# A change to a kernel

A Trainium2 kernel in raw Bass. Each change is traced through the code before it is run; then its result is given, and at the end why.

## The inputs

From the reference program:

~~~python
D_MODEL = 1024
BATCH = 1
SEQ = 512
DEPTH = 2
N_EVEN = (DEPTH + 1) // 2
N_ODD = DEPTH // 2
Q_BLOCK = 128
RMS_EPS = 1e-6
NEG_INF = -1e30
FOX_HEADS = 8
FOX_HEAD_DIM = 64
FOX_WIDTH = FOX_HEADS * FOX_HEAD_DIM
FORGET_BIAS_MEAN = 3.0
MLA_HEADS = 8
MLA_NOPE_DIM = 64
MLA_ROPE_DIM = 32
MLA_V_DIM = 64
MLA_Q_RANK = 384
MLA_KV_RANK = 256
ROPE_THETA = 10000.0
EVEN_IN_WIDTH = 3 * FOX_WIDTH + FOX_HEADS + MLA_Q_RANK + MLA_KV_RANK + MLA_ROPE_DIM
EVEN_MIX_WIDTH = FOX_WIDTH + MLA_HEADS * MLA_V_DIM
DIFF_HEADS = 8
DIFF_HEAD_DIM = 64
DIFF_V_DIM = 2 * DIFF_HEAD_DIM
ODD_IN_WIDTH = 4 * DIFF_HEADS * DIFF_HEAD_DIM + DIFF_HEADS * DIFF_V_DIM
ODD_MIX_WIDTH = DIFF_HEADS * DIFF_V_DIM
D_FF = 2816
CONV_WIDTH = 3
DEPTH_2 = 1
N_MIXERS = 2
DN_HEAD_DIM = 128
DN_HEADS = D_MODEL // DN_HEAD_DIM
DN_WIDTH = DN_HEADS * DN_HEAD_DIM
DN_CONV = 4
DN_CHUNK = 64
DN_IN = 4 * DN_WIDTH + 2 * DN_HEADS
SWA_HEAD_DIM = 64
SWA_HEADS = D_MODEL // SWA_HEAD_DIM
WINDOW = 128
def setup_inputs(seed=0):
    out = dict(first_inputs(seed))
    for name, value in second_inputs(seed + 1).items():
        if name != "x":
            out[name + "_2"] = value
    return out
def setup_inputs(seed=0):
    import zlib
    import numpy as np
    out = dict(_drawn_inputs(seed))
    spreads = {}
    factors = {'odd_lambda_k1': 2.72,
     'ffn_conv_b': 3.096,
     'norm_mix_2': 6.371,
     'norm_mlp_2': 18.443,
     'norm_final_2': 8.071,
     'dn_norm_w_2': 23.086}
    for name, (base, spread) in spreads.items():
        noise = np.random.default_rng([zlib.crc32(name.encode()), seed]).standard_normal(out[name].shape)
        drawn = base * np.exp(spread * noise) if base else spread * noise
        out[name] = jnp.asarray(drawn.astype(out[name].dtype))
    for name, factor in factors.items():
        out[name] = (out[name] * factor).astype(out[name].dtype)
    return out
~~~

## The kernel

This version passes the check below. Parts that the changes do not touch are left out, as marked.

~~~python
from contextlib import ExitStack
import numpy as np
import concourse.bass as bass
import concourse.mybir as mybir
F32 = mybir.dt.float32
F32R = mybir.dt.float32r
LOG_EXP = "natural_log_exp_and_others"
ACT = mybir.ActivationFunctionType
ALU = mybir.AluOpType
AX = mybir.AxisListType
P = 128
SEQ, DM = 512, 1024
KT = DM // P
TT = SEQ // P
H = 8
# ... lines 16 to 72 left out
    def tick(self, name, event=None, by=1):
        s = self.sem(name)
        self.count[name] += by
        if event is not None:
            assert self.open is not None or self.again or event not in self.found, event
            self.found.setdefault(event, (name, self.count[name], 0))
            if self.open is not None:
                self.open.append((event, self.count[name]))
        return s, by
    def at(self, event, i=None):
        if self.known is None:
            return self.sem("first_build"), 1
        name, value, stride = self.known[event]
        if i is None:
            return self.sem(name), value
        return self.sem(name), i * stride + value
# ... lines 89 to 99 left out
        before, self.open = dict(self.count), []
# ... lines 101 to 110 left out
def build(nc, dram, known):
    ctx = ExitStack()
    with ctx:
        ev = Events(nc, ctx, known)
        tick, at = ev.tick, ev.at
# ... lines 116 to 136 left out
        sq = sb("sq", [P, 2, SEQ])
# ... lines 138 to 142 left out
        ident, ones, window = const[:, 0:P], const[:, P:2 * P], const[:, 2 * P:]
        eps = small[:, 60:61]
# ... lines 145 to 164 left out
        qkv, S, dconst, tok, lt, dec, attnBlk, kTok = stage([
            ("qkv", [P, 24, SEQ]), ("S", [P, H, P]), ("dconst", [P, 784]), ("tok", [P, 24, 32]),
            ("lt", [P, SEQ]), ("dec", [P, SEQ]), ("attnBlk", [P, 2, 8, P]), ("kTok", [P, 2, 8, P])])
# ... lines 168 to 170 left out
        rowsG, gl, gcB = sb("rowsG", [32, P]), sb("gl", [P, H, 8]), sb("gcB", [P, SEQ])
# ... lines 172 to 181 left out
        prefix, chunk_mask, firsts, eye, pick16 = (dconst[:, 0:P], dconst[:, P:2 * P], dconst[:, 320:384], dconst[:, 704:768],
                                                   dconst[0:16, 768:784])
        merges = [dconst[:, 384 + 64 * m:448 + 64 * m] for m in range(5)]
        key_size, tot = tok[:, 0, :], tok[:, 3, :]
        base_k, expo = (tok[:, 4 + 3 * m:7 + 3 * m, :].rearrange("p a b -> p (a b)").rearrange("p (q k n) -> p q k n", q=4, k=3)
                        for m in range(2))
        shift, minus_egc, lnss = (tok[:, m, :].rearrange("p (q n) -> p q n", q=4) for m in (10, 11, 18))
        gates_raw, gates_abs, gates_log = (tok[:, m:m + 2, :].rearrange("p a b -> p (a b)").rearrange("p (k n) -> p k n", k=8)
                                       for m in (12, 14, 16))
        coef, q_floor, o_sums, o_inv = tok[:, 19, 0:8], tok[:, 20, :], tok[:, 21, :], tok[:, 22, :]
        PT = y[:].rearrange("p (a j) n -> p a j n", a=2)
        bank = [ctx.enter_context(nc.psum_tensor(f"bank{b}", [P, 512], F32)) for b in range(8)]
        w_in = [sem(f"weights_loaded{s}") for s in range(2)]
        w_hi, w_split = sem("weights_hi"), sem("weights_split")
        mm_done, evac = sem("tile_done"), sem("tile_evacuated")
# ... lines 197 to 228 left out
        def part(a):
            return slice(64 * a, 64 * a + 64)
        def token_half(f):
            return slice(256 * f, 256 * f + 256)
        def chunk(n):
            return slice(64 * n, 64 * n + 64)
        def blocks(ap):
            return ap.rearrange("p (n i) -> p n i", n=8)
        def over_free(cols):
            return cols.unsqueeze(2).to_broadcast([P, 8, 64])
        def over_chunks(m):
            return m.unsqueeze(1).to_broadcast([P, 8, 64])
# ... lines 241 to 243 left out
        def key(p, e, n):
            return chunk_cols(p, n, 1 + e, 1)
        def query(p, e, n):
# ... lines 247 to 261 left out
        def home(l):
            w, j = l // 6, l % 6
            kind, e = j // 2, j % 2
            if kind == 2:
                return qkv[:, 16 + 2 * w:18 + 2 * w, :].rearrange("p t (n e i) -> p (t n) e i", n=4, e=2)[:, :, 1 - e]
            return quarters(w)[:, :, (1 + e, 3 * e)[kind]]
# ... lines 268 to 380 left out
        def _(pe):
            mm = nc.tensor.matmul
            def three(out, w, xv, first, last, swap=False, joined=False):
                (a, b), (c, d) = (xv, w) if swap else (w, xv)
                mm(out, a, c, start=first, stop=False, skip_group_check=joined)
                mm(out, a, d, start=False, stop=False, skip_group_check=joined)
                return mm(out, b, c, start=False, stop=last, skip_group_check=joined)
# ... lines 388 to 410 left out
            def first_two_units(tag, post, prev, name):
# ... lines 412 to 421 left out
                def high(s, k, cols):
                    for tl in range(2):
                        for part_ in w(s, k, tl):
                            mm(bank[2 * s + tl][:, cols], part_, hH[:, k, cols], start=fresh[s, tl], stop=False, skip_group_check=True)
                            fresh[s, tl] = False
                def low(s, k, cols, last=False):
                    for tl in range(2):
                        ins = mm(bank[2 * s + tl][:, cols], w(s, k, tl)[0], hL[:, k, cols], start=False, stop=last, skip_group_check=True)
# ... lines 430 to 457 left out
            def wide_sums_of_half(post, prev, f):
                cols = token_half(f)
                pe.wait_ge(*at(f"{prev}.ss6.{f}"))
                mm(bank[5 + f][:, cols], ones, ss[:, cols], start=True, stop=False, skip_group_check=True)
                pe.wait_ge(*at(f"{prev}.sq7.{f}"))
                mm(bank[5 + f][:, cols], ones, sq[:, 1, cols], start=False, stop=True, skip_group_check=True)\
                    .then_inc(*tick("sums_pe", f"{post}.sum{f}"))
            def sums_of_half(post, prev, f):
                pe.wait_ge(*at(f"{prev}.ss6.{f}"))
                for t in range(2 * f, 2 * f + 2):
                    mm(bank[7][:, t:t + 1], ss[:, t * P:(t + 1) * P], ones[:, 0:1], start=t == 2 * f, stop=False, skip_group_check=True)
                pe.wait_ge(*at(f"{prev}.sq7.{f}"))
                for t in range(2 * f, 2 * f + 2):
                    last = mm(bank[7][:, t:t + 1], sq[:, 1, t * P:(t + 1) * P], ones[:, 0:1],
# ... lines 472 to 502 left out
            def token_sums(tag, event, i=None):
                pe.wait_ge(*at(event, i))
                if tag in wide_sums:
                    mm(bank[6][:], ones, ss[:], start=True, stop=True).then_inc(*tick("sums_pe", f"{tag}.sum{KT - 1}"))
                    return
                for t in range(TT):
                    last = mm(bank[7][:, t:t + 1], ss[:, t * P:(t + 1) * P], ones[:, 0:1], start=True, stop=True)
# ... lines 510 to 574 left out
            def spread_tokens(b, col, blocks_=TT):
                for t in range(blocks_):
                    last = mm(bank[b][:, t * P:(t + 1) * P], stat[:, col + t:col + t + 1].to_broadcast([P, P]), ident,
# ... lines 578 to 584 left out
            def in_step(name, u, tl, k, b, aH=hH, aL=hL, event=None):
                s = (UNIT0[name] + u) % 2
                if value_unit(name, u):
                    t, half_bank = 2 * tl + k // 4, 256 * (k // 4)
                    for kk in range(2 * (k % 4), 2 * (k % 4) + 2):
                        c = slice(kk * 256, kk * 256 + 256)
                        last = three(bank[b][:, half_bank:half_bank + 256], (wH[s][:, c], wL[s][:, c]),
                                     (hH[:, kk, t * P:(t + 1) * P], hL[:, kk, t * P:(t + 1) * P]), kk == 0, kk == KT - 1, swap=True)
# ... lines 593 to 599 left out
            def pair_scores(m):
# ... lines 601 to 617 left out
                for e in range(2):
                    if g < 4:
                        q, k = qF[half(e), g, i * P:n], kF[half(e), g, 0:n]
                    else:
                        rows = slice(0, (96, P)[e])
                        q, k = qM[rows, 2 * (g - 4) + e, i * P:n], kM[rows, 2 * (g - 4) + e, 0:n]
                        if e:
                            pe.wait_ge(*at(f"pair.biased{m - 1}.1"))
                    mm(bank[2 + e][:, 0:n], q, k, start=True, stop=True).then_inc(*tick("pair_pe", f"pair.scores{m}.{e}"))
            def pair_turn(m):
                i = TT - 1 - m % 4
                for e in range(2):
# ... lines 630 to 634 left out
                    for j in range(i + 1):
                        last = nc.tensor.transpose(bank[4 + e][:, j * P:(j + 1) * P], pair_tile(e, i)[:, j * P:(j + 1) * P], ident)
                    last.then_inc(*tick("pair_pe", f"pair.turned{m}.{e}"))
            def pair_values(g):
# ... lines 639 to 642 left out
                for j in range(TT):
                    for e in range(2):
                        last = mm(bank[6][half(e), j * P:], (vF if g < 4 else vM)[:, j, head(g % 4, e)], PT[:, e, j, j * P:],
                                  start=j == 0, stop=j == TT - 1, skip_group_check=True)
                last.then_inc(*tick("pair_pe", f"pair.values{g}"))
            def rank_sum(what, squares):
# ... lines 649 to 651 left out
                mm(bank[7][:], ones, squares, start=True, stop=True).then_inc(*tick("sums_pe", f"{what}.sums"))
# ... lines 653 to 666 left out
            for n in range(3):
                mm(bank[6][:], sq[:, 0, 0:P], sq[:, 0, :], start=True, stop=True)
# ... lines 669 to 775 left out
            def diff_scores(h, i):
                n, t0 = P * (i + 1), TILE0["odd_in"]
                if i == TT - 1:
                    pe.wait_ge(evac, t0 + max(4, 2 * qk_unit(h) + 2))
# ... lines 780 to 783 left out
                for e in range(2):
                    last = mm(bank[2 + e][:, 0:n], qk[half(e), h % 2, 0, i * P:n], qk[half(e), h % 2, 1, 0:n], start=True, stop=True)
                last.then_inc(*tick("diff_pe", f"diff.scores{h}.{i}"))
            def diff_turn(h, i):
# ... lines 788 to 794 left out
                for j in range(i + 1):
                    last = nc.tensor.transpose(bank[4][:, j * P:(j + 1) * P], ptile(probO, h, 0, i)[:, j * P:(j + 1) * P], ident)
                last.then_inc(*tick("diff_pe", f"diff.turned{h}.{i}"))
            def diff_values(h, i):
# ... lines 799 to 803 left out
                for j in range(i + 1):
                    last = mm(bank[6 + h % 2][:, i * P:(i + 1) * P], PT[:, h % 2, j, i * P:(i + 1) * P], vO[:, j, h * P:(h + 1) * P],
                              start=j == 0, stop=j == i)
                last.then_inc(*tick("diff_pe", f"diff.values{h}.{i}"))
            def diff_back(h):
# ... lines 809 to 813 left out
                for t in range(TT):
                    last = nc.tensor.transpose(bank[5][:, t * P:(t + 1) * P], sq[:, h % 2, t * P:(t + 1) * P], ident)
# ... lines 816 to 842 left out
                in_step("odd_in", u, tl, k, 4 + tl if u == 2 else tl)
            begin = ([(0, tl, k) for tl in range(2) for k in range(6)] + [(1, 0, k) for k in range(6)]
                     + [(1, 1, k) for k in range(3)] + [(0, tl, k) for tl in range(2) for k in (6, 7)]
                     + [(1, 1, k) for k in range(3, 6)]
                     + [(1, tl, k) for tl in range(2) for k in (6, 7)])
            for t, (u, tl, k) in enumerate(begin):
                diff_events(12 * 16 + t)
                if k == 0:
                    if tl == 0:
                        pe.wait_ge(w_split, UNIT0["odd_out"] + u + 1)
                    if u == 0:
                        pe.wait_ge(evac, TILE0["odd_out"] - 1 + tl)
                    else:
                        pe.wait_ge(*at(f"diff.biased{H - 1}.0.1"))
                if k in (0, 6, 7):
                    pe.wait_ge(*at(f"diff.lo{max(5, k)}"))
                in_step("odd_out", u, tl, k, 2 * u + tl, dH, dL)
# ... lines 860 to 865 stand in the diff
                    for e in range(2):
                        o = P * (n % 4) + 64 * e
                        last = mm(out[part(e), n:n + 1], sq[:, n // 4, o:o + 64], ones[:, 0:1], start=True, stop=True)
                last.then_inc(*tick("dn_scalar_pe", f"dn.{what}sum{p}"))
            n0, t0 = UNIT0["dn_qkv"], TILE0["dn_qkv"]
            pe.wait_ge(w_split, n0 + 1)
            first_two_units("mix2", "ffn_post1", "ffn1_down1", "dn_qkv")
            def third(tl, k):
                if (tl, k) == (0, 3):
                    token_sums("mix2", "mix2.ss")
                if (tl, k) == (0, 6):
                    spread("mix2")
                if (tl, k) == (0, 7):
                    pe.wait_ge(*at("dn.wba"))
                    for kk in range(KT):
                        c = slice(kk * 16, kk * 16 + 16)
                        last = three(bank[7][0:16, :], (wbaH[:, c], wbaL[:, c]), (hH[:, kk, :], hL[:, kk, :]), kk == 0, kk == KT - 1)
                    last.then_inc(*tick("dn_gate_pe", "dn.ba_rows"))
                if (tl, k) == (1, 5):
                    pe.wait_ge(*at("dn.ba_scaled"))
                    for n in range(8):
                        for e in range(2):
# ... lines 888 to 894 stand in the diff
                n, l = UNIT0[name] + u, 2 * u + tl
                if k == 0:
                    if tl == 0:
                        pe.wait_ge(w_split, n + 1)
                    if (name, u) == ("dn_qkv", 3):
                        pe.wait_ge(evac, t0 + tl + 1)
                    else:
                        pe.wait_ge(evac, TILE0[name] + l - 1)
                c = slice(k * 256 + tl * P, k * 256 + tl * P + P)
                last = three(bank[tl][:], (wH[n % 2][:, c], wL[n % 2][:, c]), (hH[:, k, :], hL[:, k, :]), k == 0, k == KT - 1)
                if k == KT - 1:
                    last.then_inc(mm_done, 1)
            def gates(t):
                if t == 4:
                    pe.wait_ge(*at("dn.gates"))
                    mm(bank[6][:, 64:96], prefix, tok[:, 17, :], start=True, stop=True)
                    mm(bank[6][:, 96:128], chunk_mask, tok[:, 17, :], start=True, stop=True)
                    for e in range(2):
                        last = mm(bank[6][:, 256 + 32 * e:288 + 32 * e], chunk_mask[:, 64 * e:64 * e + 1].to_broadcast([P, P]),
                                  tok[:, 17, :], start=True, stop=True)
# ... lines 915 to 932 stand in the diff
                        last = mm(bank[b][part(e), chunk(n)], left[part(e), chunk(n)], right[part(e), chunk(n)], start=True, stop=True)
                last.then_inc(*tick("dn_prep_pe", event))
            def to_tokens(p, f, kind, event):
                for n in range(4):
                    last = nc.tensor.transpose(bank[4][:, n * P:(n + 1) * P], (value if kind else keys)(p, 4 * f + n), ident)
                last.then_inc(*tick("dn_prep_pe", event))
            def prep(p, t):
                if t == 0:
                    if p == 0:
                        pe.wait_ge(evac, t0 + 6)
                        pe.wait_ge(*at("dn.rows"))
                        for n in range(8):
                            for e in range(2):
                                mm(bank[2][part(e), chunk(n)], ident[0:32, n:n + 1].to_broadcast([32, 64]), rowsG[:, part(e)],
# ... lines 947 to 953 stand in the diff
                        grams(p, 2, 1, f"dn.qk{p}")
                if t == 4 and p == 0:
                    pe.wait_ge(*at(f"dn.din{p}"))
                    pe.wait_ge(*at(f"dn.silu{6 * p + 3}"))
                    grams(p, 2, 1, f"dn.qk{p}")
                for rnd in range(1, 6):
                    if t == 4 + 4 * rnd:
                        pe.wait_ge(*at(f"dn.x{p}.{rnd - 1}"))
                        if rnd == 1:
                            squares_summed("q", p, bank[4][:, 0:8])
                            pe.wait_ge(*at(f"dn.attn{p}"))
                        small(2, lt, xT, f"dn.lx{p}.{rnd}")
                    if t == 6 + 4 * rnd:
                        pe.wait_ge(*at(f"dn.t{p}.{rnd}"))
                        small(3, dec, yT, f"dn.xx{p}.{rnd}")
                if t == 10:
# ... lines 970 to 981 left out
            def scan_read(p, n):
                for e in range(2):
# ... lines 984 to 986 left out
                    mm(bank[5 + e][:, P * e:P * e + P], key_query(p, e, n), S[:, 2 * p + e, :], start=True, stop=True)\
                        .then_inc(*tick("scan_pe", f"scan.ws{p}.{n}.{e}"))
            def scan_solve(p, n):
# ... lines 990 to 996 left out
                mm(bank[5][:, 2 * P:3 * P], yBlk[:, p % 2, n, :], R if n else value(p, n), start=True, stop=True)\
                    .then_inc(*tick("scan_pe", f"scan.v{p}.{n}"))
            def scan_write(p, n):
# ... lines 1000 to 1002 left out
                if n < 7:
                    pe.wait_ge(*at(f"scan.vd{p}.{n}"))
                    mm(bank[7][:, 0:2 * P], kTok[:, p % 2, n, :], vBlk[:].rearrange("p e d -> p (e d)"), start=True, stop=True)\
# ... lines 1006 to 1011 left out
                mm(bank[6][:, 0:P], attnBlk[:, p % 2, n, :], vNew[:], start=True, stop=True).then_inc(*tick("scan_pe", f"scan.at{p}.{n}"))
            def head_back(p, f):
# ... lines 1014 to 1016 left out
                for n in range(4):
                    last = nc.tensor.transpose(bank[4][:, n * P:(n + 1) * P], output(p, 4 * f + n), ident)
# ... lines 1019 to 1053 left out
            def turned(t, ks):
                for kk in ks:
                    last = nc.tensor.transpose(bank[(5, 0)[t % 2] + kk // 4][:, kk % 4 * P:kk % 4 * P + P], y[:, kk, t * P:(t + 1) * P], ident)
# ... lines 1057 to 1107 left out
        def _(act):
            def a(out, in_, func, **kw):
                return nc.scalar.activation(out, in_, func, **kw)
# ... lines 1111 to 1136 left out
            def inverse_root(dst, src, n, log, event):
                a(dst, src, ACT.Ln, bias=eps, scale=1.0 / n).then_inc(*tick("norm_act", log))
# ... lines 1139 to 1207 left out
            def half_root(post, f):
                act.wait_ge(*at(f"{post}.sum{f}"))
                if post == "final":
                    a(small[:, 2 * f:2 * f + 2], bank[7][:, 2 * f:2 * f + 2], ACT.Sqrt, bias=eps, scale=1.0 / DM)\
# ... lines 1212 to 1245 left out
            def tile_out(name, i, a_, mode, t0=0):
                tag = f"{name}.tile{a_}"
                yt = y[:, bass.ds(i * 4 + (a_ + t0), 1), :]
                xt = x[:, bass.ds(i * 4 + (a_ + t0), 1), :]
# ... lines 1250 to 1265 left out
                if name in ("mlp_down1", "mlp_down2"):
                    k = i * 4 + (a_ + t0)
# ... lines 1268 to 1271 left out
            def normed_out(name, down, following):
# ... lines 1273 to 1281 left out
                for l in range(6):
                    if l == 4 and down:
                        nc.scalar.preload_act_table_set(LOG_EXP)
# ... lines 1285 to 1320 left out
            def stream_down(name, mode, last=False, t0=0):
                for i in ev.loop(act, looped(name, 4)):
                    for a_ in range(4):
                        hi_next(name, i, a_, per=4, last=last and a_ == 3)
                        tile_out(name, i, a_, mode, t0)
            act.wait_ge(*at("in.eps"))
            nc.scalar.preload_act_table_set(LOG_EXP)
# ... lines 1328 to 1331 left out
            def gate_bias(g):
# ... lines 1333 to 1336 left out
                act.dma_start(cB[:, g % 2, :, :], dram["gate_rows"][2 * g:2 * g + 2, :].unsqueeze(0).to_broadcast([P, 2, SEQ]))\
                    .then_inc(*tick(f"gate_loaded{g}", f"gate.bias{g}", 16))
            act.wait_ge(*at("gate.min"))
            gate_log = prob[0:H, 0, 0:512]
            a(gate_log, misc[0:H, :], ACT.Abs, bias=v("b_forget")[0:H, :]).then_inc(*tick("gate_act", "gate.abs"))
# ... lines 1342 to 1344 left out
            a(gate_log, gate_log, ACT.Ln, bias=1.0).then_inc(*tick("gate_act", "gate.ln"))
            act.wait_ge(*at("gate.rows"))
# ... lines 1347 to 1350 left out
            def pair_exp(m):
                for e in range(2):
                    p_, c = pair_tile(e, TT - 1 - m % 4), 8 * (m // 4 % 2) + 2 * (m % 4) + e
                    act.wait_ge(*at(f"pair.biased{m}.{e}"))
                    a(p_, p_, ACT.Exp, scale=-1.0, bias=stat[:, c:c + 1], accum_out=small[:, 32 + c:33 + c])\
# ... lines 1356 to 1367 left out
            def rank_square(k):
                dst = (sq[:, 0, :], sq[:, 1, :], sq[:, 1, :], ss[:], sq[:, 1, :])[k]
                act.wait_ge(evac, (2, 11, 12, 13, 14)[k])
                if k in (1, 2, 4):
                    act.wait_ge(*at(("rope.key", "cq.added", "cq.squares")[k // 2]))
                a(dst, cqRaw[:, k, :], ACT.Square).then_inc(*tick("norm_act", f"cq.sq{k}"))
            for t in range(34, 240):
# ... lines 1375 to 1381 left out
                if 146 <= t < 162 and t % 2 == 0:
# ... lines 1383 to 1385 left out
                    if l == 0:
                        act.wait_ge(*at("rope.key"))
                        for e in range(2):
                            rows = slice(64 * (1 - e), 64 * (1 - e) + 32)
                            act.dma_start(kM[rows, e::2, :], misc[64:96, :].unsqueeze(1).to_broadcast([32, 4, SEQ]))\
# ... lines 1391 to 1417 left out
                if t == 188:
                    act.wait_ge(*at("rope.sin1"))
                    a(small[:, 8:9], eps, ACT.Copy).then_inc(evac, TILES["even_ukv"] + TILES["even_uq"])
# ... lines 1421 to 1432 left out
            def ffn(l):
                post_pre(("even_out", "odd_out")[l], False, f"mix_post{l}", f"ffn_pre{l}", f"ffn{l}_up0")
                for g in range(2):
# ... lines 1436 to 1438 left out
                    for i in ev.loop(act, looped(name, 2), peel=peels(name) if early else 0):
                        for s in range(2):
# ... lines 1441 to 1443 left out
                            a(ft[:, s, :], ft[:, 6 + s, :], ACT.Identity, bias=vr(f"conv{l}", m + 3 * FF_T),
# ... lines 1445 to 1459 left out
            def diff_exp(h, i):
                for e in range(2):
                    p_, c = ptile(probO, h, e, i), 8 * (h % 2) + 2 * i + e
                    act.wait_ge(*at(f"diff.biased{h}.{i}.{e}"))
                    a(p_, p_, ACT.Exp, scale=-1.0, bias=stat[:, c:c + 1], accum_out=small[:, 32 + c:33 + c])\
# ... lines 1465 to 1476 left out
            def diff_root(p):
                act.wait_ge(*at(f"diff.mean{2 * p + 1}"))
                a(small[:, 16:24], small[:, 8:16], ACT.Ln, bias=eps, scale=1.0 / P).then_inc(*tick("diff_act", f"diff.log{p}"))
# ... lines 1480 to 1516 left out
            a(identD[:], ident, ACT.Copy)
            a(maskD[:], dconst[:, 256:320], ACT.Copy).then_inc(*tick("dn_gate_act", "dn.masks"))
            def tap3(l):
                evacuated("dn_qkv", l)
                if l >= 2:
                    act.wait_ge(*at(f"dn.silu{l - 2}"))
                a(y[:, l % 2, :], y[:, 2 + l % 2, :], ACT.Copy, scale=conv_col(3, l)).then_inc(*tick("dn_conv_act", f"dn.tap3.{l}"))
            def silu(l):
                act.wait_ge(*at(f"dn.tap0.{l}"))
                a(home(l), blocks(y[:, l % 2, :]), ACT.Silu).then_inc(*tick("dn_conv_act", f"dn.silu{l}"))
            def silu_z(l):
                evacuated("dn_z", l)
                a(z_tile(l), z_tile(l), ACT.Silu).then_inc(*tick("dn_z_act", f"dn.silu_z{l}"))
            def squares_of(what, p, kind, *clear):
                act.wait_ge(*at(f"dn.silu{6 * p + 2 * kind + 1}"))
                for event in clear:
                    act.wait_ge(*at(event))
                a(sq[:].rearrange("p a (n e i) -> p (a n) e i", n=4, e=2), quarters(p)[:, :, 1:3] if kind == 0 else quarters(p)[:, :, 0:4:3],
# ... lines 1535 to 1541 stand in the diff
                for e in range(2):
                    last = a(key_size[part(1 - e), 8 * p:8 * p + 8], lnss[part(e), p, :], ACT.Exp, scale=0.5)
                last.then_inc(*tick("dn_scalar_act", f"dn.size{p}"))
                a(expo[:, p, 1, :], expo[:, p, 1, :], ACT.Exp).then_inc(*tick("dn_scalar_act", f"dn.expo{p}"))
            def softplus():
                act.wait_ge(*at("dn.z"))
                a(gates_abs, gates_raw, ACT.Abs).then_inc(*tick("dn_gate_act", "dn.abs"))
                nc.scalar.preload_act_table_set(LOG_EXP)
                a(coef, v("a_log", 0, 8), ACT.Exp)
                act.wait_ge(*at("dn.abs"))
                a(gates_abs, gates_abs, ACT.Exp, scale=-1.0).then_inc(*tick("dn_gate_act", "dn.expabs"))
                act.wait_ge(*at("dn.expabs"))
# ... lines 1554 to 1564 stand in the diff
                act.dma_start(dram["gc_rows"], rowsG[:]).then_inc(*tick("dn_rows_stored", "dn.rows_stored", 16))
            def gate_rows_in(p):
                if p == 1:
                    act.wait_ge(*at("dn.rows_stored"))
                else:
                    act.wait_ge(*at(f"dn.din{p - 1}"))
                for e in range(2):
                    act.dma_start(blocks(gcB[part(e), :]), dram["gc_rows"][8 * p:8 * p + 8, part(e)].unsqueeze(0).to_broadcast([64, 8, 64]))\
                        .then_inc(*tick(f"dn_rows_loaded{p}", f"dn.rows_in{p}" if e else None, 16))
            def prep(p, t):
                if t == (-5 if p else 1):
                    act.wait_ge(*at(f"dn.din{p}"))
                    a(dec[:], dec[:], ACT.Exp).then_inc(*tick("dn_prep_act", f"dn.dec{p}"))
                if t == 1:
                    squares_of("q", p, 1, f"dn.ksum{p}", *([f"dn.os{p - 2}.1"] if p >= 2 else []))
                for f in range(2):
                    if t == 11 + 4 * f:
# ... lines 1582 to 1584 left out
            def scan(p, n):
# ... lines 1586 to 1588 left out
                if n < 7:
                    for e in range(2):
                        last = a(vBlk[part(e), e, :], bank[5][part(e), 2 * P:3 * P], ACT.Copy, scale=expo[part(e), p, 1, n:n + 1])
                    last.then_inc(*tick("scan_act", f"scan.vd{p}.{n}"))
                a(vNew[:], bank[5][:, 2 * P:3 * P], ACT.Copy).then_inc(*tick("scan_act", f"scan.vn{p}.{n}"))
            def scan_read(p, n):
                act.wait_ge(*at(f"scan.ws{p}.{n}.1"))
                for e in range(2):
                    rows = part(e)
                    a(output(p, n)[rows, :], bank[5 + e][rows, P * e:P * e + P], ACT.Copy, scale=tok[rows, 2, 8 * p + n:8 * p + n + 1])\
                        .then_inc(*tick("scan_act", f"scan.read{p}.{n}.{e}"))
            def o_squared(p, f):
                act.wait_ge(*at(f"scan.o{p}.{4 * f + 3}"))
                act.wait_ge(*at(f"dn.os2.{f}" if p == 3 else f"dn.qsum{p + 1}"))
                a(sq[:, f, :].rearrange("p (n d) -> p n d", n=4), outputs(p, f), ACT.Square).then_inc(*tick("dn_sq_act", f"dn.osq{p}.{f}"))
            def head_hi(p, f):
                act.wait_ge(*at(f"dn.gated{p}.{f}"))
                a(o_half(oH, p, f), z_half(p, f), ACT.Copy).then_inc(*tick("dn_back_act", f"dn.hi{p}.{f}"))
            hi_early("dn_qkv", 3)
            for l in (0, 1):
# ... lines 1609 to 1620 stand in the diff
                for p, n in scans_at(t, 0):
                    if n:
                        scan_read(p, n)
                for p, n in scans_at(t, 1):
                    scan(p, n)
                gates(t)
                if t == 10:
                    gate_rows_out()
                for p in range(1, 4):
                    if t == prep_slot(p - 1) + 8:
                        gate_rows_in(p)
                for p in range(4):
                    prep(p, t - prep_slot(p))
                for l in range(4, 24):
                    if t == conv_slot(l) + first_tap(l) and l > 4:
                        tap3(l)
                    if t == conv_slot(l) + (8 if l > 4 else 14):
# ... lines 1638 to 1641 left out
                for p in range(1, 4):
                    if t == 48 * p - 8:
                        nc.scalar.preload_act_table_set(LOG_EXP)
                        key_norm(p)
# ... lines 1646 to 1649 left out
                for cols, _, slot, (p, f) in roots:
                    if t == slot:
                        act.wait_ge(*at(f"dn.var{p}.{f}"))
                        if (p, f) != (3, 1):
                            nc.scalar.preload_act_table_set(LOG_EXP)
                        a(o_inv[:, cols], o_inv[:, cols], ACT.Ln, scale=1.0 / P).then_inc(*tick("dn_scalar_act", f"dn.log{p}.{f}"))
# ... lines 1656 to 1703 left out
            a(small[:, 61:62], eps, ACT.Sqrt)
# ... lines 1705 to 1725 left out
        def _(dve):
            tt, ts, stt = nc.vector.tensor_tensor, nc.vector.tensor_scalar, nc.vector.scalar_tensor_tensor
            def chain(ins, name, event, i=None):
                ins.then_inc(*tick(name, event))
                dve.wait_ge(*at(event, i))
# ... lines 1731 to 1754 left out
            def inverse_kept(tag, name):
# ... lines 1756 to 1759 left out
                else:
                    dve.wait_ge(*at(f"{tag}.spread"))
                    chain(nc.vector.tensor_copy(rinv, bank[6][:]), "norm_dve", f"{tag}.kept")
# ... lines 1763 to 1788 left out
            def post_pre(prev, down, post, tag, name):
# ... lines 1790 to 1834 left out
                for n, k in enumerate(order):
# ... lines 1836 to 1844 left out
                    if n < KT - 1:
                        chain(last, "norm_dve", f"{tag}.squares{n}")
# ... lines 1847 to 1852 left out
            def tile_out(name, i, a_, mode, t0=0):
# ... lines 1854 to 1856 left out
                if mode != "y":
                    done(name, i * 4 + a_)
                    dst = (x if mode[0] == "x" else y)[:, bass.ds(i * 4 + (a_ + t0), 1), :]
# ... lines 1860 to 1911 left out
            def stream_down(name, mode, last=False, t0=0):
                if mode in ("y1", "x1") and t0 == 0:
                    clear_sums(name)
                for i in ev.loop(dve, looped(name, 4)):
                    for a_ in range(4):
                        lo_next(name, i, a_, per=4, last=last and a_ == 3)
                        tile_out(name, i, a_, mode, t0)
            nc.vector.memset(sq[:, 0, :], 0.0).then_inc(*tick("norm_dve", "warm.zero"))
            nc.vector.memset(eps, EPS).then_inc(*tick("norm_dve", "in.eps"))
# ... lines 1921 to 1943 left out
            for k in range(1, KT):
                dve.wait_ge(*at(f"mix_pre0.sq{k}"))
                last = tt(ss[:], y[:, 0, :] if k == 1 else ss[:], y[:, k, :], ALU.add)
                if k < KT - 1:
                    chain(last, "norm_dve", f"mix_pre0.squares{k}")
# ... lines 1949 to 1981 left out
            def pair_divided(m):
                c, i = 8 * (m // 4 % 2) + 2 * (m % 4), TT - 1 - m % 4
                dve.wait_ge(*at(f"pair.exp{m}.1"))
                chain(nc.vector.reciprocal(stat[:, 16 + c:18 + c], small[:, 32 + c:34 + c]), "pair_dve", f"pair.inverse{m}")
# ... lines 1986 to 2011 left out
            chain(ts(gate_z, misc[0:H, :], v("b_forget")[0:H, :], 0.0, ALU.add, ALU.min), "gate_dve", "gate.min")
# ... lines 2013 to 2015 left out
            chain(tt(gate_z, gate_z, gate_log, ALU.subtract), "gate_dve", "gate.logf")
            chain(nc.vector.tensor_tensor_scan(gate_log, gate_one, gate_z, 0.0, ALU.mult, ALU.add), "gate_dve", "gate.summed")
            ts(gate_rows[0:H, :], gate_log, -1.0, None, ALU.mult).then_inc(*tick("gate_dve", "gate.rows"))
            for t in range(34, 240):
# ... lines 2020 to 2028 left out
                if t == 57:
                    dve.wait_ge(*at("in.rope"))
                    tt(sq[64:96, 1, :], misc[96:128, :], rope[96:128, 1, :], ALU.mult).then_inc(*tick("rope_dve", "rope.key_sin"))
                    chain(tt(misc[64:96, :], misc[64:96, :], rope[64:96, 0, :], ALU.mult), "rope_dve", "rope.key_cos")
                    tt(misc[64:96, :], misc[64:96, :], sq[64:96, 1, :], ALU.add).then_inc(*tick("rope_dve", "rope.key"))
# ... lines 2034 to 2061 left out
            def ffn(l):
                post_pre(("even_out", "odd_out")[l], False, f"mix_post{l}", f"ffn_pre{l}", f"ffn{l}_up0")
                for g in range(2):
                    name = f"ffn{l}_up{g}"
                    early = 4 * (g == 0)
                    for i in ev.loop(dve, looped(name, 2), peel=peels(name) if early else 0):
                        for s in range(2):
# ... lines 2069 to 2075 left out
                            chain(stt(c[:, 1:], gate[:, 0:SEQ - 1], vr(f"conv{l}", m + FF_T), c[:, 1:], ALU.mult, ALU.add),
# ... lines 2077 to 2099 left out
            for w, event in enumerate(("lam.first", "lam.dots")):
                o = 128 * w
                chain(nc.vector.tensor_tensor_reduce(lamt[:, 0:64], lam[:, o:o + 64], lam[:, o + 64:o + 128], 1.0, 0.0,
                                                     ALU.mult, ALU.add, lamt[:, 64 + w:65 + w]), "lam_dve", event)
            dve.wait_ge(*at("lam.exp"))
            chain(tt(lamt[:, 68:69], lamt[:, 67:68], lamt[:, 66:67], ALU.subtract), "lam_dve", "lam.difference")
# ... lines 2106 to 2133 left out
            def diff_prob(h, i):
                c = 8 * (h % 2) + 2 * i
                dve.wait_ge(*at(f"diff.exp{h}.{i}.1"))
                chain(nc.vector.reciprocal(stat[:, 16 + c:18 + c], small[:, 32 + c:34 + c]), "diff_dve", f"diff.inverse{h}.{i}")
                chain(ts(stat[:, 17 + c:18 + c], stat[:, 17 + c:18 + c], small[:, 32 + c:33 + c], lamt[:, 68:69], ALU.mult, ALU.mult),
# ... lines 2139 to 2144 left out
            def diff_mean(h):
# ... lines 2146 to 2150 left out
                chain(nc.vector.tensor_reduce(small[:, o:o + 4], ss[:].rearrange("p (t d) -> p t d", t=TT), AX.X, ALU.add),
                      "diff_dve", f"diff.sum{h}")
                nc.vector.tensor_copy(stat[:, 32 + o:36 + o], r).then_inc(*tick("diff_dve", f"diff.kept{h}"))
                chain(tt(small[:, o:o + 4], small[:, o:o + 4], r, ALU.mult), "diff_dve", f"diff.once{h}")
                tt(small[:, 8 + o:12 + o], small[:, o:o + 4], r, ALU.mult).then_inc(*tick("diff_dve", f"diff.mean{h}"))
            def diff_factors(p):
                dve.wait_ge(*at(f"diff.root{p}"))
                dve.wait_ge(*at(f"diff.kept{2 * p + 1}"))
                chain(tt(small[:, 24:32], small[:, 16:24], stat[:, 32:40], ALU.mult), "diff_dve", f"diff.whole{p}")
# ... lines 2160 to 2201 left out
            tt(wbaL[:], wba[:], wbaH[:].bitcast(F32), ALU.subtract).then_inc(*tick("dn_gate_dve", "dn.wba"))
# ... lines 2203 to 2218 left out
                    dve.wait_ge(*at(f"dn.silu{18 + l}"))
                tt(z_tile(l), bank[l % 2][:], rinv, ALU.mult).then_inc(evac, 1)
            def tap(l, n):
                d = 3 - n
                dve.wait_ge(*at(f"dn.tap{n + 1}.{l}"))
                stt(y[:, l % 2, d:], y[:, 2 + l % 2, 0:SEQ - d], conv_col(n, l), y[:, l % 2, d:],
                    ALU.mult, ALU.add).then_inc(*tick("dn_conv_dve", f"dn.tap{n}.{l}"))
            def gate_inputs():
                dve.wait_ge(*at("dn.ba"))
                by8 = bank[6][:, 0:64].rearrange("p (n k) -> p k n", k=8)
                tt(gates_raw, by8, v("dt_bias", 0, 8).unsqueeze(2).to_broadcast([P, 8, 8]), ALU.add)\
                    .then_inc(*tick("dn_gate_dve", "dn.z"))
            def gate_logs():
                dve.wait_ge(*at("dn.z"))
                dve.wait_ge(*at("dn.ln"))
                chain(stt(gates_raw, gates_raw, 0.0, gates_abs, ALU.max, ALU.add), "dn_gate_dve", "dn.softplus")
# ... lines 2235 to 2240 stand in the diff
                    chain(nc.vector.tensor_copy(tok[:, 1, :], bank[6][:, 64:96]), "dn_gate_dve", "dn.gc_copied")
                    quad = [tok[:, m, :].rearrange("p (q n) -> p q n", q=4) for m in (16, 1)]
# ... lines 2243 to 2248 stand in the diff
                    for e in range(2):
                        last = ts(tok[part(1 - e), 11, :], tok[part(e), 2, :], -1.0, None, ALU.mult)
# ... lines 2251 to 2260 stand in the diff
                nc.vector.tensor_reduce(lnss[:, p, :], blocks(sq[:, 0, :]), AX.X, ALU.add).then_inc(*tick("dn_scalar_dve", f"dn.ksum{p}"))
            def key_base(p):
                dve.wait_ge(*at(f"dn.lnss{p}"))
                dve.wait_ge(*at("dn.base"))
                tt(shift[:, p, :], lnss[:, p, :], base_k[:, p, 0, :], ALU.add).then_inc(*tick("dn_scalar_dve", f"dn.shift{p}"))
                tt(expo[:, p, 1, :], base_k[:, p, 1, :], lnss[:, p, :], ALU.subtract).then_inc(*tick("dn_scalar_dve", f"dn.exponents{p}"))
            def prep(p, t):
                yp = yT
                if t == (-6 if p else 0):
                    dve.wait_ge(*at(f"dn.masked{p}" if p else "dn.spread0"))
                    dve.wait_ge(*at(f"dn.shift{p}"))
                    tt(blocks(dec[:]), blocks(gcB[:] if p else bank[2][:]), over_free(shift[:, p, :]), ALU.subtract)\
                        .then_inc(*tick("dn_prep_dve", f"dn.din{p}"))
# ... lines 2274 to 2280 stand in the diff
                if t == 4:
                    dve.wait_ge(*at(f"dn.qk{p}"))
                    for e in range(2):
                        last = tt(attnBlk[part(e), p % 2, :, part(e)], blocks(bank[2][part(e), :]), blocks(dec[part(e), :]), ALU.mult)
                    last.then_inc(*tick("dn_prep_dve", f"dn.attn{p}"))
                if t == 8:
                    dve.wait_ge(*at(f"dn.qsum{p}"))
                    ts(q_floor[:, 8 * p:8 * p + 8], bank[4][:, 0:8], EPS, EPS * P * P, ALU.add, ALU.mult)\
                        .then_inc(*tick("dn_prep_dve", f"dn.qs{p}"))
                for rnd in range(1, 6):
                    if t == 4 + 4 * rnd:
                        dve.wait_ge(*at(f"dn.lx{p}.{rnd}"))
                        tt(blocks(dec[:]), blocks(bank[2][:]), over_chunks(merges[rnd - 1]), ALU.mult)\
                            .then_inc(*tick("dn_prep_dve", f"dn.t{p}.{rnd}"))
                    if t == 6 + 4 * rnd:
                        dve.wait_ge(*at(f"dn.xx{p}.{rnd}"))
                        dve.wait_ge(*at(f"dn.y{p}.{rnd - 1}"))
                        if rnd < 5:
                            chain(tt(yp, yp, bank[3][:], ALU.subtract), "dn_prep_dve", f"dn.y{p}.{rnd}")
                            nc.vector.transpose(xT[:], yp).then_inc(*tick("dn_prep_dve", f"dn.x{p}.{rnd}"))
                        else:
                            for e in range(2):
                                last = tt(yBlk[part(1 - e), p % 2, :, part(e)], blocks(yp[part(e), :]), blocks(bank[3][part(e), :]), ALU.subtract)
                            last.then_inc(*tick("dn_prep_dve", f"dn.y{p}.{rnd}"))
                for f in range(2):
                    if t == 19 + 4 * f:
# ... lines 2307 to 2309 left out
                        tt(four_values(p, f), bank[4][:].rearrange("p (n d) -> p n d", n=4), b4,
                           ALU.mult).then_inc(*tick("dn_prep_dve", f"dn.bv{p}.{f}"))
            def scan_right(p, n):
                if n == 1:
                    dve.wait_ge(*at("dn.minus"))
                for e in range(2):
                    dve.wait_ge(*at(f"scan.ws{p}.{n}.{e}"))
                    rows = part(1 - e)
                    last = stt(R[rows, :], bank[5 + e][rows, P * e:P * e + P], minus_egc[rows, p, n:n + 1], value(p, n)[rows, :], ALU.mult, ALU.add)
# ... lines 2319 to 2339 left out
            def o_summed(p, f):
                dve.wait_ge(*at(f"dn.osq{p}.{f}"))
                o = 8 * p + 4 * f
                nc.vector.tensor_reduce(o_sums[:, o:o + 4], sq[:, f, :].rearrange("p (n d) -> p n d", n=4), AX.X, ALU.add)\
                    .then_inc(*tick("dn_scalar_dve", f"dn.os{p}.{f}"))
# ... lines 2345 to 2369 left out
            tt(rows16[:], bank[7][0:16, :], rinv[0:16, :], ALU.mult).then_inc(*tick("dn_gate_dve", "dn.ba_scaled"))
# ... lines 2371 to 2378 left out
            for t in range(208 + len(out_begin)):
# ... lines 2380 to 2395 left out
                for p in range(1, 4):
                    if t == 48 * p - 9:
                        key_sums(p)
# ... lines 2399 to 2402 left out
                for cols, slot, _, (p, f) in roots:
                    if t == slot:
# ... lines 2405 to 2407 left out
                        tt(o_inv[:, cols], o_sums[:, cols], q_floor[:, cols], ALU.add).then_inc(*tick("dn_scalar_dve", f"dn.var{p}.{f}"))
# ... lines 2409 to 2487 left out
        def _(pool):
            def masked(m):
# ... lines 2490 to 2492 left out
                else:
                    pool.wait_ge(*at(f"gate.bias{g}"))
# ... lines 2495 to 2505 left out
            for e in range(2):
                last = nc.gpsimd.memset(yBlk[part(e), :, :, part(e)], 0.0)
# ... lines 2508 to 2510 left out
            for e in range(2):
                nc.gpsimd.memset(attnBlk[part(e), :, :, part(1 - e)], 0.0)
                last = nc.gpsimd.memset(vBlk[part(e), 1 - e, :], 0.0)
            last.then_inc(*tick("dn_zero_pool", "dn.zero"))
            for p in range(1, 4):
                pool.wait_ge(*at(f"dn.masked{p - 1}" if p > 1 else "dn.zero"))
                pool.wait_ge(*at(f"dn.rows_in{p}"))
                nc.gpsimd.tensor_tensor(blocks(gcB[:]), blocks(gcB[:]), over_chunks(maskD[:].bitcast(F32)), ALU.add)\
                    .then_inc(*tick("dn_mask_pool", f"dn.masked{p}"))
    return ev.found
def constants():
# ... lines 2522 to 2524 left out
    const = np.concatenate([np.eye(P), np.ones((P, P)), window], 1)
    dist = np.where(u <= FAR + i, u - (FAR + i), NEG)
    chunk = (i // 64) == (j // 64)
    r, c = i % 64, np.arange(64)[None, :]
    masks = [chunk & (i <= j), chunk, np.where(r <= c, 0.0, NEG), (r % 2 == 0) & (c == r + 1)]
# ... lines 2530 to 2545 left out
def kernel(**inputs):
# ... lines 2547 to 2611 left out
    def program(known):
        nc = bacc.Bacc("TRN2", target_bir_lowering=False, num_devices=1, dynamic_dma_scratch_size=8192)
        dram = {n: nc.dram_tensor(f"in_{n}", t.shape, F32, kind="ExternalInput").ap() for n, t in arrays.items()}
        dram["gate_rows"] = nc.dram_tensor("gate_rows", (H, SEQ), F32, kind="Internal").ap()
        dram["gc_rows"] = nc.dram_tensor("gc_rows", (32, P), F32, kind="Internal").ap()
        dram["out"] = nc.dram_tensor("out", (SEQ, DM), F32, kind="ExternalOutput").ap()
# ... lines 2618 to 2622 left out
~~~

## The check

Each version is built for the chip and then run in the instruction-level simulator with its race detector on. The run must end, and the outputs must be finite and agree with the reference within bounds. A version can fail by a data race, a semaphore race, a deadlock, NaN or inf, wrong values, a read of memory that it has not written, or a refusal by the build. The simulator fills memory that was never written with NaN and refuses most reads of bytes that still belong to an earlier tile.

## Change 1, to the kernel above

~~~diff
--- before.py
+++ after.py
@@ -860,6 +860,11 @@
             last_units("odd_out", lambda u, tl, k, b: in_step("odd_out", u, tl, k, b, dH, dL), "mix_post1",
                        lambda k: (dH[:, k, :], dL[:, k, :]))
             ffn(1)
+            def grams(p, b, kind, event):
+                for n in range(8):
+                    for e in range(2):
+                        last = mm(bank[b][part(e), chunk(n)], key(p, e, n), (key, query)[kind](p, e, n), start=True, stop=True)
+                last.then_inc(*tick("dn_prep_pe", event))
             def squares_summed(what, p, out):
                 pe.wait_ge(*at(f"dn.{what}sq{p}"))
                 for n in range(8):
@@ -888,7 +893,9 @@
                             last = mm(bank[6][part(e), 8 * n:8 * n + 8], rows16[0:16, chunk(n)], pick16[:, 8 * e:8 * e + 8],
                                       start=True, stop=True)
                     last.then_inc(*tick("dn_gate_pe", "dn.ba"))
-                    squares_summed("k", 0, bank[7][:, 0:8])
+                    pe.wait_ge(*at("dn.silu1"))
+                    pe.wait_ge(*at("dn.ba_scaled"))
+                    grams(0, 7, 0, "dn.kk0")
             pe.wait_ge(w_split, n0 + 3)
             unit_tiles(0, KT, hH, hL, 4, within=third)
             def dense(name, u, tl, k):
@@ -915,18 +922,13 @@
                     last.then_inc(*tick("dn_gate_pe", "dn.gc"))
                 if t == 7:
                     pe.wait_ge(*at("dn.gc_copied"))
-                    pe.wait_ge(*at("dn.lnss0"))
-                    nc.tensor.transpose(bank[7][0:32, 0:P], tok[:, 1, :], ident).then_inc(*tick("dn_gate_pe", "dn.rows_turned"))
+                    pe.wait_ge(evac, t0 + 5)
+                    nc.tensor.transpose(bank[4][0:32, 0:P], tok[:, 1, :], ident).then_inc(*tick("dn_gate_pe", "dn.rows_turned"))
             def key_scalars(p, t):
                 if p and t == 38:
                     pe.wait_ge(*at(f"dn.bv{p - 1}.1"))
                     pe.wait_ge(*at(f"dn.silu{6 * p + 1}"))
                     grams(p, 4, 0, f"dn.kk{p}")
-            def grams(p, b, kind, event):
-                for n in range(8):
-                    for e in range(2):
-                        last = mm(bank[b][part(e), chunk(n)], key(p, e, n), (key, query)[kind](p, e, n), start=True, stop=True)
-                last.then_inc(*tick("dn_prep_pe", event))
             def small(b, left, right, event):
                 for n in range(8):
                     for e in range(2):
@@ -947,7 +949,6 @@
                                    start=n == 0, stop=False, skip_group_check=True)
                         last = mm(blocks(bank[2][:]), identD[:], over_chunks(maskD[:]), start=False, stop=True, skip_group_check=True)
                         last.then_inc(*tick("dn_prep_pe", "dn.spread0"))
-                        grams(p, 3, 0, f"dn.kk{p}")
                     else:
                         pe.wait_ge(*at(f"dn.y{p - 1}.5"))
                         pe.wait_ge(*at(f"dn.silu{6 * p + 3}"))
@@ -1535,7 +1536,7 @@
                   ACT.Square).then_inc(*tick("dn_sq_act", f"dn.{what}sq{p}"))
             def key_norm(p):
                 act.wait_ge(*at(f"dn.ksum{p}"))
-                a(lnss[:, p, :], lnss[:, p, :] if p else bank[7][:, 0:8], ACT.Ln, bias=eps)\
+                a(lnss[:, p, :], lnss[:, p, :], ACT.Ln, bias=eps)\
                     .then_inc(*tick("dn_scalar_act", f"dn.lnss{p}"))
             def key_exponents(p):
                 act.wait_ge(*at(f"dn.exponents{p}"))
@@ -1554,11 +1555,14 @@
                 a(gates_abs, gates_abs, ACT.Ln, bias=1.0).then_inc(*tick("dn_gate_act", "dn.ln"))
             def gates(t):
                 if t == 5:
+                    nc.scalar.preload_act_table_set(LOG_EXP)
+                    key_norm(0)
                     act.wait_ge(*at("dn.base"))
                     for e in range(2):
                         last = a(gl[:, e::2, :], bank[6][:, 256 + 32 * e:288 + 32 * e].rearrange("p (q n) -> p q n", q=4), ACT.Exp)
                     last.then_inc(*tick("dn_gate_act", "dn.totals"))
                     a(tok[:, 2, :], tok[:, 1, :], ACT.Exp).then_inc(*tick("dn_gate_act", "dn.egc"))
+                if t == 7:
                     key_exponents(0)
             def gate_rows_out():
                 act.wait_ge(*at("dn.rows"))
@@ -1609,12 +1613,10 @@
                 tap3(l)
             for l in (0, 1):
                 silu(l)
-            squares_of("k", 0, 0)
             for l in (2, 3):
                 tap3(l)
             silu(2)
             softplus()
-            key_norm(0)
             tap3(4)
             silu(3)
             for t in range(208 + len(out_begin)):
@@ -2235,6 +2237,8 @@
                 stt(gates_log, gates_raw, -1.0, coef.unsqueeze(2).to_broadcast([P, 8, 8]), ALU.mult, ALU.mult)\
                     .then_inc(*tick("dn_gate_dve", "dn.gates"))
             def gates(t):
+                if t == 0:
+                    key_sums(0)
                 if t == 2:
                     dve.wait_ge(*at("dn.gates"))
                     dve.wait_ge(*at("dn.gc"))
@@ -2243,6 +2247,7 @@
                     chain(tt(base_k[:, :, 0, :], quad[1], quad[0], ALU.subtract), "dn_gate_dve", "dn.begun")
                     tt(base_k[:, :, 1, :], bank[6][:, 96:128].rearrange("p (q n) -> p q n", q=4), base_k[:, :, 0, :], ALU.subtract)\
                         .then_inc(*tick("dn_gate_dve", "dn.base"))
+                if t == 5:
                     key_base(0)
                 if t == 9:
                     dve.wait_ge(*at("dn.egc"))
@@ -2251,10 +2256,11 @@
                     last.then_inc(*tick("dn_gate_dve", "dn.minus"))
                 if t == 7:
                     dve.wait_ge(*at("dn.rows_turned"))
-                    nc.vector.tensor_copy(rowsG[:], bank[7][0:32, 0:P]).then_inc(*tick("dn_gate_dve", "dn.rows"))
+                    nc.vector.tensor_copy(rowsG[:], bank[4][0:32, 0:P]).then_inc(*tick("dn_gate_dve", "dn.rows"))
             def key_sums(p):
                 dve.wait_ge(*at(f"dn.kk{p}"))
-                dve.wait_ge(*at(f"dn.qsum{p - 1}"))
+                if p:
+                    dve.wait_ge(*at(f"dn.qsum{p - 1}"))
                 if p >= 2:
                     dve.wait_ge(*at(f"dn.os{p - 2}.0"))
                 chain(tt(blocks(sq[:, 0, :]), blocks(bank[4][:]), over_chunks(eye), ALU.mult), "dn_scalar_dve", f"dn.diag{p}")
@@ -2274,7 +2280,7 @@
                 if t == (1 if p else 2):
                     dve.wait_ge(*at(f"dn.kk{p}"))
                     dve.wait_ge(*at(f"dn.dec{p}"))
-                    chain(tt(lt[:], bank[4 if p else 3][:], dec[:], ALU.mult), "dn_prep_dve", f"dn.lt{p}")
+                    chain(tt(lt[:], bank[4 if p else 7][:], dec[:], ALU.mult), "dn_prep_dve", f"dn.lt{p}")
                     chain(tt(blocks(yp), blocks(lt[:]), over_chunks(firsts), ALU.mult), "dn_prep_dve", f"dn.first{p}")
                     chain(tt(blocks(yp), over_chunks(eye), blocks(yp), ALU.subtract), "dn_prep_dve", f"dn.y{p}.0")
                     nc.vector.transpose(xT[:], yp).then_inc(*tick("dn_prep_dve", f"dn.x{p}.0"))
~~~

### Trace

1. Hunks in order.
   - PE: `grams` is defined earlier, with unchanged text.
   - PE `third` at (1, 5): `squares_summed("k", 0, bank[7][:, 0:8])` is replaced by waits on `dn.silu1` and `dn.ba_scaled`, then `grams(0, 7, 0, "dn.kk0")`, which writes all of bank 7.
   - PE `gates` t == 7: the transpose of `tok[:, 1, :]` moves from bank 7 to bank 4; its wait changes from `dn.lnss0` to `evac >= t0 + 5`.
   - PE: the old `grams` definition is removed.
   - PE `prep` for p = 0: `grams(p, 3, 0, ...)` is removed.
   - ACT `key_norm`: the input is always `lnss[:, p, :]`.
   - ACT `gates`: `key_norm(0)` with a table preload at t == 5; `key_exponents(0)` moves to t == 7.
   - ACT: `squares_of("k", 0, 0)` and the early `key_norm(0)` are removed.
   - DVE `gates`: `key_sums(0)` at t == 0; `key_base(0)` moves from t == 2 to t == 5; `rowsG` is copied from bank 4.
   - DVE `key_sums`: the `dn.qsum{p - 1}` wait is guarded by `if p:`.
   - DVE `prep`: `lt` for p = 0 reads bank 7 in place of bank 3.

2. `grams` is now called inside `third`, run by `unit_tiles(0, KT, hH, hL, 4, within=third)`. The definition stands after `ffn(1)` and before that call, so the name exists. Its loops issue 16 matmuls of 64 by 64, n = 0..7 and e = 0, 1: (n=0, e=0) writes `bank[7][0:64, 0:64]`, (0, 1) writes `bank[7][64:128, 0:64]`, and (7, 1) writes `bank[7][64:128, 448:512]`. Each is `start=True, stop=True`. Can a later start spoil an earlier block? A start clears bits, not data, by the Trainium skill's PSUM page, and nothing accumulates here. All 512 columns of both halves are written.

3. Who owns bank 7 before `grams`? At (0, 7) the gate rows go to `bank[7][0:16, :]`; DVE reads them in `tt(rows16[:], bank[7][0:16, :], rinv[0:16, :], ALU.mult)`, which ticks `dn.ba_scaled`. PE waits for that event twice at (1, 5), so the overwrite follows the read.

4. Are the key operands ready? `key(0, e, n)` reads the columns that `silu(0)` and `silu(1)` write through `home`. The wait on `dn.silu1` is by ACT's semaphore `dn_conv_act`, whose count also covers `dn.silu0`. The removed squares also required silu 1 before PE could pass this point (`squares_of` waits on `dn.silu{6 * p + 2 * kind + 1}` = silu1, and PE waited on `dn.ksq0`), so no longer dependency chain is introduced.

5. Who supplies `dn.ksum0` now? Formerly it was PE's `squares_summed("k", 0, ...)`. Now `key_sums(0)` on DVE ends in `tensor_reduce(lnss[:, p, :], ...)` with `dn.ksum0` on `dn_scalar_dve`. Its users are `key_norm(0)` and `squares_of("q", 0, 1, "dn.ksum0")`; both look the event up by name, so the changed semaphore follows.

6. Which bank does `key_sums(0)` read? The products for p = 0 are in bank 7 (step 2). The printed body is `dve.wait_ge(*at("dn.kk0"))`, then `tt(blocks(sq[:, 0, :]), blocks(bank[4][:]), over_chunks(eye), ALU.mult)`. The source is fixed at bank 4. The same diff writes `bank[4 if p else 7]` in `prep`, but this line is context and has no such choice. For p = 1..3 `grams(p, 4, 0, ...)` fills bank 4, so the line fits only those.

7. What is in bank 4 at DVE t == 0? The third unit of `dn_qkv` is told base bank 4, so its tile tl = 0 is tile 4 in bank 4. The new wait `evac >= t0 + 5` before reuse of bank 4 agrees: five tiles, 0 to 4, evacuated. The body of `unit_tiles` is left out, but both printed lines point the same way. PE's next printed write of bank 4 is the t == 7 transpose. So bank 4 holds the raw, unnormalized projection of tile 4: written, finite, and signed.

8. Does that read race? The tile 4 matmuls precede the `grams` on PE, and the tensor page says MATMULs complete in program order; DVE waits on `dn.kk0`, ticked by the last gram. So the write is before the read. The next write, the transpose at t == 7, waits on `dn.gc_copied`, ticked by DVE in t == 2, after `key_sums(0)` was chained. The read is ordered on both sides.

9. Follow the values. `eye` selects in partition r the column r % 64 of each 64-wide chunk. For n = 0, r = 5 gives `bank[4][5, 5]`; for n = 3, r = 70 gives `bank[4][70, 198]`; for n = 7, r = 127 gives `bank[4][127, 511]`. The reduce over X leaves that single value. Of the 128 × 8 values of `lnss[:, 0, :]`, each is a plain projection output, not a squared length, so about half are negative. `key_norm(0)` then computes `Ln(lnss + eps)`; eps cannot lift values of ordinary size above zero. The logarithm of a negative number is NaN.

10. Does the NaN reach anything? `key_base(0)` adds `lnss[:, 0, :]` into `shift[:, 0, :]`, which is subtracted to form `dec`; then comes `Exp`, then `lt`, the solve, and every pair 0 head. `key_size` is `Exp` of 0.5 × `lnss` too. It runs on through the scan to the output.

11. Could a hang come earlier? ACT t == 5: `dn.ksum0` from DVE t == 0, `dn.base` from DVE t == 2. DVE t == 5: `dn.lnss0` from ACT's `key_norm(0)`, first in its t == 5. ACT t == 7: `dn.exponents0` from DVE t == 5. PE t == 7: `dn.gc_copied` and tile 4's evacuation, which needs nothing from PE t == 7. DVE t == 7: `dn.rows_turned`. No cycle appears.

12. Other reuse: `lt` for p = 0 reads bank 7 after `dn.kk0`, and the transpose that once overwrote part of bank 7 now sits in bank 4. The next printed bank 7 write is `scan_write`, downstream of the solve that `lt` begins. `sq[:, 0, :]` is rewritten by ACT for q only after `dn.ksum0`. The new operands are legal: VectorE takes one PSUM input.

13. Weighing: banks, waits and order hold, but `key_sums(0)` takes its diagonal from bank 4 while the grams lie in bank 7. This is certain on every schedule. The forecast is NaN from the `Ln` of negative projections; merely wrong finite values are the alternative if the simulator's logarithm were tolerant.

Verdict before the run: it produces NaN or inf (chance of passing: 3 in 100).

### Result

The version produced NaN or inf.

~~~text
NonfiniteError: dt.float32@tok_98_set+576:[[768, 128], [1, 8]]_acted has 525 nan elements, 51.26953125%
~~~

## Trying a fix

Steps 6 and 9 found it. In `tok`, row size 768, offset 576 is 18 × 32: columns 0 to 7 there are `lnss[:, 0, :]`, which `key_norm(0)` writes. Its 525 NaN among 1024 values match step 9's "about half". `key_sums(0)` must read bank 7.

~~~diff
--- before.py
+++ after.py
@@ -2264,5 +2264,5 @@
                 if p >= 2:
                     dve.wait_ge(*at(f"dn.os{p - 2}.0"))
-                chain(tt(blocks(sq[:, 0, :]), blocks(bank[4][:]), over_chunks(eye), ALU.mult), "dn_scalar_dve", f"dn.diag{p}")
+                chain(tt(blocks(sq[:, 0, :]), blocks(bank[4 if p else 7][:]), over_chunks(eye), ALU.mult), "dn_scalar_dve", f"dn.diag{p}")
                 nc.vector.tensor_reduce(lnss[:, p, :], blocks(sq[:, 0, :]), AX.X, ALU.add).then_inc(*tick("dn_scalar_dve", f"dn.ksum{p}"))
             def key_base(p):
~~~

The diagonal of pair 0 now comes from the bank that `grams(0, 7, 0, "dn.kk0")` fills, so each value is a sum of squares and its logarithm with `eps` is finite. The existing wait on `dn.kk0` orders the read, and no count changes. The partition order matches that of pairs 1 to 3. The remaining risk is a fault that the NaN hid, such as a left-out use of bank 7 or bank 4; the printed waits make that unlikely. Chance of passing: 88 in 100.

The patched version passed the check.

The pass confirms that pair 0's diagonal belongs to bank 7 and shows no second fault behind the NaN, in the simulator only, as the patched version was not run on a chip. The patch cures the fault: it changes one operand, adds no wait and gives up no part of the change. The other printed reader of these products, `lt` in `prep`, already chose bank 7. The moved waits were not tested one by one.

## Why change 1 failed

The rule is arithmetic in the code: a logarithm of a squared length needs a sum of squares, in `key_sums` the diagonal of the key products themselves, which is never negative, while a signed projection can be. Before the change, pair 0 got its sums from `squares_summed("k", 0, bank[7][:, 0:8])`, and `key_sums` ran for p = 1 to 3, whose products are in bank 4. A chip would read the same wrong bank and get wrong logarithms (not run).

The trace in hindsight. The forecast was right. Steps 6 and 9 decided it, and they hold.

Step 7 rests partly on the left-out body of `unit_tiles` for what bank 4 holds; that it is tile 4's signed projection stays likely, as the run names only the NaN. The result settles the doubt in step 13 whether the values would stay finite. The moved waits and bank reuse of steps 8, 11 and 12 stand in the patched version, which cleared the check in the simulator only.

To carry over. When a change puts one case of a product in another buffer, such as another PSUM bank, check every reader of that product for that case, including unchanged helper lines that the change newly calls for it.
